# A change to a kernel

A Trainium2 kernel in raw Bass. Each change is traced through the code before it is run; then its result is given, and at the end why.

## The inputs

From the reference program:

~~~python
D_MODEL = 1024
BATCH = 1
SEQ = 512
DEPTH = 1
CTX_LEN = 256
GRID_W = 64
NORM_EPS = 1e-6
RW_HEAD = 64
RW_HEADS = D_MODEL // RW_HEAD
RW_DIM = RW_HEADS * RW_HEAD
RW_DECAY_LORA = 64
RW_AAA_LORA = 64
RW_GATE_LORA = 128
RW_GN_EPS = 64e-5
RW_COLS = 3 * RW_DIM + 2 * RW_DECAY_LORA + 2 * RW_AAA_LORA + RW_GATE_LORA
RW_SPLITS = (RW_DIM, 2 * RW_DIM, 3 * RW_DIM, 3 * RW_DIM + 2 * RW_DECAY_LORA, 3 * RW_DIM + 2 * RW_DECAY_LORA + 2 * RW_AAA_LORA)
SSM_DIM = 2 * D_MODEL
SSM_HEAD = 64
SSM_HEADS = SSM_DIM // SSM_HEAD
SSM_GROUPS = 4
SSM_HPG = SSM_HEADS // SSM_GROUPS
SSM_STATE = 128
SSM_CONV = 5
SSM_CHUNK = 128
SSM_BC = SSM_GROUPS * SSM_STATE
SSM_CONV_DIM = SSM_DIM + 2 * SSM_BC
SSM_COLS = SSM_DIM + SSM_CONV_DIM + 2 * SSM_HEADS
GATE_COLS = 2 * D_MODEL
N_IN = RW_COLS + SSM_COLS + GATE_COLS
IN_SPLITS = (RW_COLS, RW_COLS + SSM_COLS)
N_EXPERTS = 16
EXPERT_FF = 1024
EC_CAPACITY = 2
F32 = jnp.float32
DEPTH_2 = 2
N_MIXERS = 2
N_HGRN_LAYERS = DEPTH_2 // 2
def setup_inputs(seed=0):
    out = dict(first_inputs(seed))
    for name, value in second_inputs(seed + 1).items():
        if name != "x":
            out[name + "_2"] = value
    return out
def setup_inputs(seed=0):
    import zlib
    import numpy as np
    out = dict(_drawn_inputs(seed))
    spreads = {}
    factors = {'norm2_post': 8.0,
     'rw_w2': 3.039,
     'rw_a0': 3.124,
     'rw_ln_w': 6.165,
     'rw_ln_b': 5.531,
     'ssm_conv_b': 2.825,
     'ssm_d': 4.442,
     'ssm_norm': 4.393,
     'ctx_2': 3.279,
     'norm1_g_2': 4.995,
     'norm2_g_2': 2.816,
     'attn_q_gain_2': 8.0,
     'attn_k_gain_2': 8.0,
     'attn_sink_2': 8.0,
     'hgrn_o_gain_2': 8.0,
     'hgrn_lb_logits_2': 6.599,
     'ffn_conv_b_2': 8.0}
    for name, (base, spread) in spreads.items():
        noise = np.random.default_rng([zlib.crc32(name.encode()), seed]).standard_normal(out[name].shape)
        drawn = base * np.exp(spread * noise) if base else spread * noise
        out[name] = jnp.asarray(drawn.astype(out[name].dtype))
    for name, factor in factors.items():
        out[name] = (out[name] * factor).astype(out[name].dtype)
    return out
~~~

## The kernel

This version passes the check below. Parts that the changes do not touch are left out, as marked.

~~~python
from contextlib import ExitStack
import numpy as np
import concourse.bass as bass
from concourse import mybir
F32 = mybir.dt.float32
F32R = mybir.dt.float32r
ALU = mybir.AluOpType
ACT = mybir.ActivationFunctionType
AX = mybir.AxisListType.X
P = 128
BANK = 512
class Stage(ExitStack):
# ... lines 13 to 15 left out
    def sem(self, name):
        self.sems.append(self.nc.alloc_semaphore(name))
        return self.sems[-1]
# ... lines 19 to 27 left out
LAT, CTX = 512, 256
TOK = LAT + CTX
CH = 128
SHIFTED = LAT + 1 + CTX
PADDED = SHIFTED + 2
C_DECAY = float(np.exp(-0.5))
K_T, V_T, XW_T, XA_T, XBC_T, DT_T, R_T, XG_T, Z_T, GATE_T = 0, 8, 16, 17, 18, 42, 43, 51, 52, 68
def rwkv(nc, pt, loras, params, edges, consts, ya):
    w2, a2, g2 = loras
    TILES, LEVELS, RAW = KD, 7, TOK + 3
    ORDER = ((4, 5, 0, 1, 2, 3), (5, 4, 3, 2, 1, 0))
    PIECES = ((0, LAT, 0), (LAT, TOK, 1))
    BA, BR, KA, KR = 0, 24, 40, 64
    with Stage(nc) as ctx:
        def sb(n, shape, dt=F32):
            return ctx.enter_context(nc.sbuf_tensor(f"rw_{n}", shape, dt))
        def sem(n):
            return ctx.sem(f"rw_{n}")
        raw = sb("raw", [P, 3, RAW])
        small = sb("small", [P, 3, TOK])
        rk = sb("rk", [P, 2, TOK])
        val = sb("val", [P, 2, TOK])
        par, col, edge = sb("par", [P, 2, 16]), sb("col", [P, 2, 8]), sb("edge", [P, 8])
        edge_col = sb("edge_col", [P, 4])
        lora_w = sb("lora_w", [P, 2, 3, P])
        ident, blockones, centre = sb("ident", [P, CH]), sb("blockones", [P, CH]), sb("centre", [P, CH])
        tiny = sb("tiny", [P, 4])
        mask_g = sb("mask_g", [P, 2, 4, CH])
        mask_x = sb("mask_x", [P, LEVELS, 3, 64], mybir.dt.uint8)
        keep = sb("keep", [P, 6 * (CH + 1)])
        work = sb("work", [P, 4, 2, 6, CH + 1])
        halves = sb("halves", [P, 2, 2, TOK])
        kk, rstd = sb("kk", [P, TOK]), sb("rstd", [P, TOK])
        bonus = sb("bonus", [P, 2, LAT])
        ar = sb("ar", [P, 2, 6, 2, CH])
        bk = sb("bk", [P, 2, 2, 6, CH])
        mg = sb("mg", [P, 80, CH])
        vt, bkt = sb("vt", [P, 6, CH]), sb("bkt", [P, 6, 2, 2, CH])
        av = sb("av", [P, 2, 6, 2, CH])
        mt, g0 = sb("mt", [P, 4, 2, CH]), sb("g0", [P, 4, 2, CH])
        st, sf = sb("st", [P, 5, 2, CH]), sb("sf", [P, 2, CH])
        fac = sb("fac", [P, 2, 6])
        ys, yq, outp = sb("ys", [P, LAT]), sb("yq", [P, LAT]), sb("outp", [P, LAT])
        big = ctx.enter_context(nc.psum_tensor("rw_big", [P, 8, BANK], F32))
        flat = big[:].rearrange("p b n -> p (b n)")
        sig, run, up, down = (work[:, n] for n in range(4))
        aa, keff = halves[:, 0], halves[:, 1]
        bm, km = bk[:, 0], bk[:, 1]
        wu = bk[:].rearrange("p a d c n -> p (a d c n)").rearrange("p (c d w h k) -> p c d w h k", c=6, d=2, w=2, h=2)
        W_F = 4 * 2 * 6 * (CH + 1)
        H_F = 2 * 2 * TOK
        xs_at, xt_at = 0, 24 * CH
        def work_ap(off, dims):
            return bass.AP(work, off, [[W_F, P]] + dims)
        def split(lv):
            w = 1 << lv
            blocks = [[2 * w, 64 // w]] if w < 64 else []
            return blocks + ([[1, w]] if w > 1 or not blocks else [])
        def packed(lv):
            w = 1 << lv
            blocks = [[w, 64 // w]] if w < 64 else []
            return blocks + ([[1, w]] if w > 1 or not blocks else [])
        def t1_ap(buf, off, dims):
            return bass.AP(halves, buf * 8 * CH + off, [[H_F, P]] + dims)
        def bank(n):
            return big[:, n]
        def bank_ap(n, off, dims):
            return bass.AP(big, n * BANK + off, [[8 * BANK, P]] + dims)
        def slot(kind, d, c, h):
            return kind + d * (12 if kind in (BA, KA) else 8) + 2 * c + h
        T_BANK, X_BANK, XT_BANK, HOP, Y = (0, 1), (2, 3), (4, 5), 6, 7
        UNITS = [(lv, u) for lv in range(LEVELS) for u in range(3)]
        N_UNITS = len(UNITS)
        const_in, edge_in, raw_in, par_in = sem("const_in"), sem("edge_in"), sem("raw_in"), sem("par_in")
        cleared, edge_shifted, edge_done, shifted, centre_done, bonus_done = (sem(n) for n in ("cleared", "edge_shifted", "edge_done", "shifted", "centre_done", "bonus_done"))
# ... lines 103 to 112 stand in the diff
            @block.sync
            def _(sp):
                for dst, src in ((ident[:], consts["ident"]), (blockones[:], consts["blockones"]), (mask_x[:], consts["mask_x"]),
                                 (mask_g[:], consts["mask_g"].rearrange("p d (k n) -> p d k n", k=4)),
                                 (keep[:], consts["keep"].rearrange("p c n -> p (c n)")), (edge[:], edges)):
                    sp.dma_start(dst, src).then_inc(const_in, 16)
                def streams(n, row, count):
                    for a, b, o in PIECES[:count]:
                        yield raw[:, n, a + 1 + o:b + 1 + o], pt[row, :, a:b]
                sp.wait_ge(cleared, 1)
                for n, (row, count) in enumerate(((XW_T, 2), (XA_T, 2), (XG_T, 1))):
                    for dst, src in streams(n, row, count):
                        sp.dma_start(dst, src).then_inc(edge_in, 16)
                for i in range(TILES):
                    if i:
                        sp.wait_ge(shifted, i)
                    else:
                        sp.wait_ge(edge_shifted, 1)
                    for n, (row, count) in enumerate(((R_T, 1), (K_T, 2), (V_T, 2))):
                        for dst, src in streams(n, row + i, count):
                            sp.dma_start(dst, src).then_inc(raw_in, 16)
                    if i >= 2:
                        sp.wait_ge(out_done, i - 1)
                        sp.dma_start(ya[i - 2], outp[:]).then_inc(stored, 16)
                    sp.dma_start(par[:, i % 2], params[i]).then_inc(par_in, 16)
                    for n, w in enumerate((w2, a2, g2)):
                        sp.dma_start(lora_w[:, i % 2, n], w[:, i * P:(i + 1) * P]).then_inc(par_in, 16)
                for i in range(TILES - 2, TILES):
                    sp.wait_ge(out_done, i + 1)
                    sp.dma_start(ya[i], outp[:]).then_inc(stored, 16)
                sp.wait_ge(stored, 16 * TILES)
            @block.gpsimd
            def _(pool):
                pool.memset(raw[:], 0.0)
                pool.memset(tiny[:, 0:1], -1e-12)
                pool.memset(tiny[:, 1:2], 64e-5)
                pool.memset(tiny[:, 2:3], 1e-12)
                pool.drain().then_inc(cleared, 1)
                def weigh_centre(i):
                    s = i % 2
                    mu = par[:, s, 0:6].rearrange("p (n m) -> p n m", m=2)
                    pool.wait_ge(par_in, 64 * i + 64)
                    pool.tensor_tensor(col[:, s, 0:3], mu[:, :, 0], mu[:, :, 1], ALU.add)
                    pool.tensor_scalar(col[:, s, 7:8], par[:, s, 11:12], -1.0, 1.0, ALU.mult, ALU.add)
                    pool.drain()
                    pool.tensor_scalar(col[:, s, 0:3], col[:, s, 0:3], -1.0, 1.0, ALU.mult, ALU.add)
                    pool.drain()
                    pool.wait_ge(raw_in, 80 * i + 80)
                    for n in range(3):
                        for a, b, o in PIECES[:1 + (n > 0)]:
                            last = pool.tensor_scalar(shifted_part(s, n, a, b), raw[:, n, a + 1 + o:b + 1 + o], col[:, s, n:n + 1], None, ALU.mult)
# ... lines 164 to 169 stand in the diff
                    last.then_inc(eye_done, 1)
                    if i + 1 < TILES:
                        pool.wait_ge(bonus_done, i + 1)
                        weigh_centre(i + 1)
            @block.vector
            def _(dve):
                def edges_shift():
                    dve.wait_ge(const_in, 16 * 6)
                    e = edge[:].rearrange("p (n m) -> p n m", m=2)
                    dve.tensor_tensor(edge_col[:, 0:3], e[:, 0:3, 0], e[:, 0:3, 1], ALU.add)
                    dve.scalar_tensor_tensor(centre[:], blockones[:], -1.0 / 64, ident[:], ALU.mult, ALU.add)
                    dve.drain()
                    dve.tensor_scalar(edge_col[:, 0:3], edge_col[:, 0:3], -1.0, 1.0, ALU.mult, ALU.add)
                    dve.drain()
                    dve.wait_ge(edge_in, 16 * 5)
                    pieces = [(n, a, b, o) for n in range(3) for a, b, o in PIECES[:2 - n // 2]]
                    for n, a, b, o in pieces:
                        dve.tensor_scalar(small[:, n, a:b], raw[:, n, a + 1 + o:b + 1 + o], edge_col[:, n:n + 1], None, ALU.mult)
                    for m in range(2):
                        dve.drain()
                        for n, a, b, o in pieces:
                            last = dve.scalar_tensor_tensor(small[:, n, a:b], raw[:, n, a + 2 * m + o:b + 2 * m + o], edge[:, 2 * n + m:2 * n + m + 1],
                                                            small[:, n, a:b], ALU.mult, ALU.add)
                    last.then_inc(edge_shifted, 1)
                def shift_step(i, k):
                    m, q = divmod(k, 5)
                    s, n = i % 2, (q + 1) // 2
                    a, b, o = PIECES[q in (2, 4)]
                    if k == 0:
                        dve.wait_ge(centre_done, i + 1)
                    if k == 5:
                        dve.drain()
                    out = shifted_part(s, n, a, b)
                    step = dve.scalar_tensor_tensor(out, raw[:, n, a + 2 * m + o:b + 2 * m + o], par[:, s, 2 * n + m:2 * n + m + 1], out, ALU.mult, ALU.add)
                    if k == 9:
                        step.then_inc(shifted, 1)
                def hops(i):
                    for n in range(1, 5):
                        for d in range(2):
                            f = fac[:, d, ORDER[d][n]:ORDER[d][n] + 1]
                            dve.scalar_tensor_tensor(sf[:, d], st[:, n - 1, d], f, g0[:, n - 1, d], ALU.mult, ALU.add)
                        dve.drain()
                        dve.wait_ge(hop_ready, 4 * i + n)
                        for d in range(2):
                            f = fac[:, d, ORDER[d][n]:ORDER[d][n] + 1]
                            dve.scalar_tensor_tensor(st[:, n, d], big[:, HOP, (n % 2 * 2 + d) * CH:(n % 2 * 2 + d + 1) * CH], f, sf[:, d], ALU.mult, ALU.add)
                        dve.drain().then_inc(hop_done, 1)
                def readout(i, step):
                    s = i % 2
                    if step == 0:
                        dve.wait_ge(yr_done, i + 1)
                        dve.tensor_tensor(ys[:], bank(HOP), yq[:], ALU.mult).then_inc(cent_used, 1)
                    elif step == 1:
                        dve.drain()
                        dve.tensor_scalar(ys[:], ys[:], par[:, s, 13:14], par[:, s, 14:15], ALU.mult, ALU.add)
                    elif step == 2:
                        dve.wait_ge(bg_ready, i + 1)
                        dve.tensor_tensor(yq[:], bank(HOP), val[:, s, 0:LAT], ALU.mult)
                    elif step == 3:
                        dve.drain()
                        dve.tensor_tensor(ys[:], ys[:], yq[:], ALU.add)
                    else:
                        dve.drain()
                        if i:
                            dve.wait_ge(stored, 16 * i)
                        dve.tensor_tensor(outp[:], bank(Y), ys[:], ALU.mult).then_inc(out_done, 1)
                def prepare(i):
                    s = i % 2
                    dve.memset(sig[:, :, :, 0:1], 0.0)
                    dve.drain()
                    flat_of = lambda t, d: t[:, d].rearrange("p c n -> p (c n)")
                    for d in range(2):
                        dve.wait_ge(sig_done, 2 * i + d + 1)
                        dve.tensor_tensor_scan(flat_of(run, d), keep[:], flat_of(sig, d), 0.0, ALU.mult, ALU.add)
                    dve.drain()
                    for d in range(2):
                        dve.tensor_tensor(sig[:, d], run[:, d], run[:, d, :, 64:65].to_broadcast([P, 6, CH + 1]), ALU.subtract).then_inc(run_ready, 1)
                    for d in range(2):
                        dve.wait_ge(aa_done, 2 * i + d + 1)
# ... lines 249 to 259 stand in the diff
                    if i:
                        dve.wait_ge(y_ready, i)
                    for d in range(2):
# ... lines 263 to 279 stand in the diff
                        for h in range(2):
                            bank_j = bank(2 * d + h)
                            if c < 4:
                                out = bass.AP(mg, slot(BA, d, c, h) * CH, [[80 * CH, P], [40 * CH, 2], [(24 - 4 * d) * CH, 2], [1, CH]])
                                four = "p (a b n) -> p a b n"
                                dve.tensor_tensor(out, bank_j.rearrange(four, a=2, b=2), mask_g[:, d].rearrange("p (a b) n -> p a b n", b=2), ALU.mult).then_inc(g_masked, 1)
                            else:
                                out = bass.AP(mg, slot(BA, d, c, h) * CH, [[80 * CH, P], [40 * CH, 2], [1, CH]])
                                strict = mask_g[:, d].rearrange("p (a b) n -> p a b n", b=2)[:, :, 0]
                                dve.tensor_tensor(out, bank_j[:, 0:2 * CH].rearrange("p (a n) -> p a n", a=2), strict, ALU.mult).then_inc(g_masked, 1)
                def choose(out, data, lv, first):
                    mask = bass.AP(mask_x, lv * 192 + 64 * first, [[LEVELS * 192, P], [64, 2], [0, 4]] + packed(lv))
                    return dve.copy_predicated(out, mask, data)
                def update(i, n):
                    lv, u = UNITS[n]
                    w = 1 << lv
                    xs_out = work_ap(xs_at + u * 4 * CH, [[12 * CH + w, 2], [CH, 4]] + split(lv))
                    xt_out = work_ap(xt_at + u * 4 * CH + w, [[12 * CH - w, 2], [CH, 4]] + split(lv))
                    if u == 0:
                        dve.drain()
                    if lv == 0:
                        dve.wait_ge(t_ready, N_UNITS * i + n + 1)
                        choose(xs_out, bank_ap(T_BANK[n % 2], 0, [[256, 2], [64, 4]] + packed(lv)), lv, 0)
                        straight = bass.AP(mg, slot(BA, 0, 2 * u, 0) * CH + w, [[80 * CH, P], [12 * CH - w, 2], [CH, 4]] + split(lv))
                        choose(xt_out, straight, lv, 1).then_inc(x_updated, 1)
                        return
                    dve.wait_ge(xx_ready, 18 * i + n - 2)
                    if lv < LEVELS - 1:
                        choose(xs_out, bank_ap(X_BANK[n % 2], 0, [[256, 2], [64, 4]] + packed(lv)), lv, 0)
                    choose(xt_out, bank_ap(XT_BANK[n % 2], 0, [[256, 2], [64, 4]] + packed(lv)), lv, 1).then_inc(x_updated, 1)
                def post(i, c, d):
                    k = 2 * c + d
                    n = ORDER[d].index(c)
                    b = bank(2 + k % 4)
                    dve.wait_ge(post_ready, 12 * i + k + 1)
                    if 1 <= n < 5:
                        last = dve.tensor_tensor(mt[:, n - 1, d], b[:, 0:CH], blockones[:], ALU.mult)
                    if c < 4:
                        last = dve.tensor_tensor(ar[:, d, c, 1], b[:, CH:2 * CH], ar[:, d, c, 1], ALU.add)
                    if n < 5:
                        out = g0[:, n - 1, d] if n else st[:, 0, d]
                        last = dve.scalar_tensor_tensor(out, b[:, 2 * CH:3 * CH], fac[:, d, c:c + 1], blockones[:], ALU.mult, ALU.mult)
                    last.then_inc(post_done, 1)
                edges_shift()
                dve.wait_ge(cleared, 1)
                for k in range(10):
                    shift_step(0, k)
                for i in range(TILES):
                    if i:
                        dve.drain()
                        hops(i - 1)
                    prepare(i)
                    for c in range(6):
                        mask_products(i, c)
                        if c == 0:
                            dve.tensor_tensor(bonus[:, i % 2], keff[:, 0, 0:LAT], keff[:, 1, 0:LAT], ALU.add)
                        elif c == 1:
                            dve.scalar_tensor_tensor(bonus[:, i % 2], rk[:, 0, 0:LAT], par[:, i % 2, 12:13], bonus[:, i % 2], ALU.mult, ALU.mult).then_inc(bonus_done, 1)
                        if i and c:
                            readout(i - 1, c - 1)
                        elif not c:
                            dve.drain()
                    dve.wait_ge(eye_done, i + 1)
                    for n in range(N_UNITS):
                        update(i, n)
                        if i + 1 < TILES and 3 <= n < 13:
                            shift_step(i + 1, n - 3)
                    for c in range(6):
                        for d in range(2):
                            post(i, c, d)
                dve.drain()
                hops(TILES - 1)
                for step in range(5):
                    readout(TILES - 1, step)
            @block.scalar
            def _(act):
# ... lines 356 to 369 left out
                def prepare(i):
                    s = i % 2
                    act.wait_ge(shifted, i + 1)
                    act.activation(rstd[:], rk[:, 1], ACT.Square, scale=par[:, s, 10:11]).then_inc(sq_done, 1)
# ... lines 374 to 389 left out
                    for d in range(2):
                        act.wait_ge(run_ready, 2 * i + d + 1)
                        act.activation(up[:, d], sig[:, d], ACT.Exp, scale=-C_DECAY)
                        act.activation(down[:, d], sig[:, d], ACT.Exp, scale=C_DECAY).then_inc(decays_done, 1)
# ... lines 394 to 414 left out
                    act.wait_ge(t_ready, N_UNITS * i + n + 1)
                    if n >= 5:
                        act.wait_ge(xx_ready, 18 * i + n - 4)
                    act.copy(t1_ap(n % 2, 0, [[4 * CH + w, 2], [CH, 4]] + split(lv)),
                             bank_ap(T_BANK[n % 2], 0, [[256, 2], [64, 4]] + packed(lv))).then_inc(t_copied, 1)
                act.wait_ge(cleared, 1)
                act.wait_ge(const_in, 16 * 6)
                for i in range(TILES):
                    act.wait_ge(par_in, 64 * i + 64)
                    prepare(i)
                    for k in range(14):
                        evict_transposed(i, k)
                    for u in range(3):
                        copy_values(i, u)
                    for n in range(3, N_UNITS):
                        copy_t(i, n)
                    act.preload_act_table_set("sigmoid_and_others")
                    for c in range(6):
                        act.wait_ge(wu_ready, 6 * i + c + 1)
                        act.copy(wu[:, c].rearrange("p d w h k -> p (d w h k)"), bank(c % 2)).then_inc(wu_copied, 1)
                act.preload_act_table_set("natural_log_exp_and_others")
                y_copy(TILES - 1)
                y_square(TILES - 1)
                y_rstd(TILES - 1)
            @block.tensor
            def _(pe):
                HALF = ((0, 64), (64, 128))
                def lora(m, i, ready):
                    for a, b, _ in PIECES:
                        for d in range(2):
                            rows = slice(64 * d, 64 * d + 64)
                            last = pe.matmul(flat[:, 1024 * d + a:1024 * d + b], lora_w[rows, i % 2, m], small[rows, m, a:b], start=True, stop=True)
                    last.then_inc(ready, 1)
                def hop(i, n):
                    if n > 1:
                        pe.wait_ge(hop_done, 4 * i + n - 1)
                    for d in range(2):
                        last = pe.matmul(big[:, HOP, (n % 2 * 2 + d) * CH:(n % 2 * 2 + d + 1) * CH], mt[:, n - 1, d], st[:, n - 1, d], start=True, stop=True)
                    last.then_inc(hop_ready, 1)
                def outputs(i):
                    pe.wait_ge(hop_done, 4 * i + 4)
                    for c in range(4):
                        for d in range(2):
                            n = ORDER[d].index(c)
                            last = pe.matmul(big[:, Y, c * CH:(c + 1) * CH], st[:, n - 1, d], ar[:, d, c, 1], start=False, stop=c == 3 and d == 1)
                    last.then_inc(y_ready, 1)
                def centred(i):
                    pe.wait_ge(ys_done, i + 1)
                    pe.matmul(bank(HOP), centre[:], ys[:], start=True, stop=True).then_inc(cent_ready, 1)
                def variance(i):
                    pe.wait_ge(yq_done, i + 1)
                    pe.matmul(bank(Y), blockones[:], yq[:], start=True, stop=True).then_inc(var_ready, 1)
                def bonus_gate(i):
                    pe.wait_ge(cent_used, i + 1)
                    pe.wait_ge(yr_done, i + 1)
                    pe.matmul(bank(HOP), blockones[:], bonus[:, i % 2], start=True, stop=True)
                    pe.matmul(bank(Y), lora_w[:, i % 2, 2], small[:, 2, 0:LAT], start=True, stop=True).then_inc(bg_ready, 1)
                def prepare(i):
                    pe.wait_ge(par_in, 64 * i + 64)
                    if i:
                        pe.wait_ge(wu_copied, 6 * i)
                        pe.wait_ge(post_done, 12 * i)
                    lora(0, i, lw_ready)
                    if i:
                        hop(i - 1, 1)
                    pe.wait_ge(sq_done, i + 1)
                    for a, b, _ in PIECES:
                        last = pe.matmul(flat[:, 4 * BANK + a:4 * BANK + b], blockones[:], rstd[:, a:b], start=True, stop=True)
                    last.then_inc(norm_ready, 1)
                    if i:
                        hop(i - 1, 2)
                        hop(i - 1, 3)
                    pe.wait_ge(sig_done, 2 * i + 2)
                    lora(1, i, la_ready)
                    if i:
# ... lines 490 to 496 stand in the diff
                        pe.wait_ge(tr_copied, 14 * i + k - 1)
                    else:
                        pe.wait_ge(rstd_done, i + 1)
                    if k < 2:
                        sources = [val[:, i % 2, c * CH:(c + 1) * CH] for c in ((0, 1, 2, 3), (4, 5))[k]]
                    else:
                        d, c = divmod(k - 2, 6)
                        sources = [ar[:, d, c, 0], bm[:, d, c], km[:, d, c]]
                    for n, src in enumerate(sources):
                        last = pe.transpose(b[:, n * CH:(n + 1) * CH], src, ident[:])
                    last.then_inc(tr_ready, 1)
                def products(i, c):
                    for d in range(2):
                        if c:
                            pe.wait_ge(g_masked, 24 * i + 4 * c - 2 + 2 * d)
                        else:
                            pe.wait_ge(aa_done, 2 * i + 2)
                        width = 2 * CH if c < 4 else CH
                        for n, src in enumerate((bm, km)):
                            for h in range(2):
                                rows = slice(64 * h, 64 * h + 64)
                                moving = ar[rows, d, c].rearrange("p a n -> p (a n)")[:, 0:width]
                                last = pe.matmul(big[:, 2 * d + h, n * width:(n + 1) * width], src[rows, d, c], moving, start=True, stop=True)
                        last.then_inc(g_ready, 1)
                def matrices(u):
                    return [(d, 2 * u + q, h, (d * 4 + 2 * q + h) * 64) for d in range(2) for q in range(2) for h in range(2)]
                def in_halves(b, q, m, lv):
                    part = big[m[0]:m[1], b, q:q + 64]
                    return part if lv in (0, 6) else part.rearrange("p (x w) -> p x w", w=1 << lv)
                def left(i, n):
                    lv, u = UNITS[n]
                    if n == 0:
                        pe.wait_ge(g_masked, 24 * i + 24)
                        pe.wait_ge(eye_done, i + 1)
                    elif 2 <= n < 5:
                        pe.wait_ge(x_updated, N_UNITS * i + n - 1)
                    elif n >= 5:
                        pe.wait_ge(x_updated, N_UNITS * i + n - 2)
                        pe.wait_ge(t_copied, 18 * i + n - 4)
                    for d, c, h, q in matrices(u):
                        for m in HALF:
                            last = pe.matmul(in_halves(T_BANK[n % 2], q, m, lv), mg[:, slot(BA, d, c, h), m[0]:m[1]],
                                             work_ap(xs_at + ((d * 6 + c) * 2 + h) * CH + (d << lv), split(lv)), start=True, stop=True)
                    last.then_inc(t_ready, 1)
                def right(i, n):
                    lv, u = UNITS[n]
                    if n < 5:
                        pe.wait_ge(pv_copied, 3 * i + 3)
                        pe.wait_ge(tr_copied, 14 * i + 14)
                    else:
                        pe.wait_ge(x_updated, N_UNITS * i + n - 1)
                    pe.wait_ge(t_copied, 18 * i + n - 2)
                    for d, c, h, q in matrices(u):
                        t_at = (d * 4 + 2 * (c % 2) + h) * CH
                        x_at = xt_at + ((d * 6 + c) * 2 + h) * CH
                        for m in HALF:
                            if lv < LEVELS - 1:
                                pe.matmul(in_halves(X_BANK[n % 2], q, m, lv), work_ap(x_at + m[0], [[1, 64]]),
                                          t1_ap(n % 2, t_at + (d << lv), split(lv)), start=True, stop=True)
                        for m in HALF:
                            last = pe.matmul(in_halves(XT_BANK[n % 2], q, m, lv), t1_ap(n % 2, t_at + m[0], [[1, 64]]),
                                             work_ap(x_at + ((1 - d) << lv), split(lv)), start=True, stop=True)
                    last.then_inc(xx_ready, 1)
                def values(i, u):
                    if u == 2:
                        pe.wait_ge(pv_copied, 3 * i + 1)
                    for d, c, h, q in matrices(u):
                        for m in HALF:
                            last = pe.matmul(big[m[0]:m[1], X_BANK[u % 2], q:q + 64], mg[:, slot(KA, d, c, h), m[0]:m[1]], vt[:, c, 64 * h:64 * h + 64], start=True, stop=True)
                    last.then_inc(pv_ready, 1)
                def value_outputs(i):
                    if i:
                        pe.wait_ge(out_done, i)
                    for c in range(4):
                        for d in range(2):
                            for h in range(2):
                                pe.matmul(big[64 * h:64 * h + 64, Y, c * CH:(c + 1) * CH], vt[:, c, 64 * h:64 * h + 64], mg[:, slot(KR, d, c, h)],
                                          start=c == 0 and d == 0, stop=False)
                def solve(i, c):
                    if c >= 2:
                        pe.wait_ge(wu_copied, 6 * i + c - 1)
                    pe.wait_ge(x_updated, N_UNITS * i + 18 + c // 2 + 1)
                    for d in range(2):
                        for h in range(2):
                            for m in HALF:
                                out = bass.AP(big, m[0] * 8 * BANK + (c % 2) * BANK + d * 256 + h * 64, [[8 * BANK, 64], [CH, 2], [1, 64]])
                                last = pe.matmul(out, work_ap(xt_at + ((d * 6 + c) * 2 + h) * CH + m[0], [[1, 64]]),
                                                 av[:, d, c, h].rearrange("p (w k) -> p w k", w=2), start=True, stop=True)
                    last.then_inc(wu_ready, 1)
                def apply(i, c):
                    pe.wait_ge(wu_copied, 6 * i + c + 1)
                    for d in range(2):
                        k, n = 2 * c + d, ORDER[d].index(c)
                        b = 2 + k % 4
                        if k >= 4:
                            pe.wait_ge(post_done, 12 * i + k - 3)
                        else:
                            pe.wait_ge(x_updated, N_UNITS * i + N_UNITS)
                        w_all, u_all = (wu[:, c, d, a].rearrange("p h k -> p (h k)") for a in range(2))
                        if 1 <= n < 5:
                            for m in HALF:
                                last = pe.matmul(big[m[0]:m[1], b, 0:CH], w_all[:, m[0]:m[1]], bkt[:, c, d, 0], start=True, stop=True)
                        if c < 4:
                            for h in range(2):
                                pe.matmul(big[64 * h:64 * h + 64, b, CH:2 * CH], wu[:, c, d, 0, h], mg[:, slot(BR, d, c, h)], start=True, stop=True)
                            for h in range(2):
                                last = pe.matmul(big[64 * h:64 * h + 64, Y, c * CH:(c + 1) * CH], wu[:, c, d, 1, h], mg[:, slot(BR, d, c, h)], start=False, stop=False)
                        if n < 5:
                            for m in HALF:
                                pe.matmul(big[m[0]:m[1], b, 2 * CH:3 * CH], bkt[:, c, d, 1, m[0]:m[1]], vt[:, c], start=True, stop=False)
                            for m in HALF:
                                last = pe.matmul(big[m[0]:m[1], b, 2 * CH:3 * CH], bkt[:, c, d, 0, m[0]:m[1]], u_all, start=False, stop=True)
                        last.then_inc(post_ready, 1)
                pe.wait_ge(const_in, 16 * 6)
                pe.wait_ge(edge_done, 1)
                for i in range(TILES):
# ... lines 613 to 625 stand in the diff
                    for u in range(2):
                        values(i, u)
                    left(i, 2)
                    values(i, 2)
                    value_outputs(i)
                    left(i, 3)
                    for n in range(3, N_UNITS):
                        if n + 1 < N_UNITS:
                            left(i, n + 1)
                        right(i, n)
                    solve(i, 0)
                    for c in range(6):
                        if c < 5:
                            solve(i, c + 1)
                        apply(i, c)
                pe.wait_ge(wu_copied, 6 * TILES)
                pe.wait_ge(post_done, 12 * TILES)
                for n in range(1, 5):
                    hop(TILES - 1, n)
                outputs(TILES - 1)
                centred(TILES - 1)
                variance(TILES - 1)
                bonus_gate(TILES - 1)
ROWS, GRID = 8, 64
CONV = 5
CV_W = LAT + 2 + CTX + 4
CV_OUT = CV_W - 4
GH = 8
def ssm(nc, pt, dt_bias, a_log, d_skip, params, consts, u_out):
    with Stage(nc) as ctx:
        def sb(n, shape, dt=F32):
            return ctx.enter_context(nc.sbuf_tensor(f"ss_{n}", shape, dt))
        def sem(n):
            return ctx.sem(f"ss_{n}")
        NG = 4
        ident, tri, ones, one = sb("ident", [P, CH]), sb("tri", [P, 2, CH]), sb("ones", [P, CH]), sb("one", [P, 1])
        ident_r, mask_r = sb("ident_r", [P, CH], F32R), sb("mask_r", [P, 2, 4, CH], F32R)
        bias, alog, skip = sb("bias", [64, 1]), sb("alog", [P, 64]), sb("skip", [P, 32])
        par = sb("par", [P, NG * 6, 8])
        kinds = sb("kinds", [P, 7, 6, 2, 32])
        nat, raw = sb("nat", [P, 6, LAT]), sb("raw", [P, 6, CV_W])
        xs_c = sb("xs_c", [P, 4, CV_OUT])
        bc = sb("bc", [P, 2, 2, CV_OUT])
        ex = sb("ex", [P, 4, CV_OUT])
        z, ez = sb("z", [P, 4, LAT]), sb("ez", [P, 4, LAT])
        xtok, btok, cbt = sb("xtok", [P, 2, 6 * 512]), sb("btok", [P, 2, 6, CH]), sb("cbt", [P, 2, 4, CH])
        xw, xdt, xs = sb("xw", [P, 2, 512]), sb("xdt", [P, 2, 512]), sb("xs", [P, 2, 512])
        seg = sb("seg", [P, 4, 4, CH])
        h, hf, tmp = sb("h", [P, 2, 2, 512]), sb("hf", [P, 512]), sb("tmp", [P, 2, 512])
        ys = sb("ys", [P, 4, 512])
        dtf = xtok[0:64, 0, 0:3 * TOK].rearrange("p (k t) -> p k t", t=TOK)
        big = ctx.enter_context(nc.psum_tensor("ss_big", [P, 8, 512], F32))
        ROWS_B, INTER, STATE, TR = (4, 5), 6, 7, 7
        DT, DTA, CUM, ECUM, ETOT, WJ, NCUM = range(7)
        ORDER = ([4, 5, 0, 1, 2, 3], [5, 4, 3, 2, 1, 0])
        steps = [(n, d) for n in range(6) for d in range(2)]
        TURNS = 9
        names = ("const_in dt_in dt_ready dt_abs dtt_ready dtt_copied dta_ready cum_ready cums_done kinds_done masks_done pads group_in permuted tap_done conv_done "
                 "sig_done silu_done tr_ready tr_copied xw_done state_ready h_done inter_ready tmp_done row_ready exp_done g_done xdt_done xs_done skip_done "
                 "intra_ready tmp_used ys_copied ty_ready z_in z_sig out_done stored").split()
        S = {n: sem(n) for n in names}
        def heads(ap):
            return ap.rearrange("p (h n) -> p h n", n=64)
        def kind(k, c, d, g):
            return kinds[:, k, c, d, GH * g:GH * g + GH].unsqueeze(2).to_broadcast([P, GH, 64])
        def token_tile(ap, c):
            a = c * CH if c < 4 else LAT + 2 + (c - 4) * CH
            return ap[:, a:a + CH]
        def tile(g, t):
            return xs_c[:, t] if t < 4 else bc[:, g % 2, t - 4]
        def tiles(g, pair):
            return xs_c[:, 2 * pair:2 * pair + 2] if pair < 2 else bc[:, g % 2]
        def ex_tiles(pair):
            return ex[:, 2 * (pair % 2):2 * (pair % 2) + 2]
        def state_no(g, n, d):
# ... lines 701 to 1081 left out
        S = {n: ctx.sem(f"ro_{n}") for n in (
            "loaded logits maxed exped aff_done rows_ready slots_done cols_ready hot_done weighted_done ht_ready ht_copied xe_ready xe_copied sel_ready sel_copied stored").split()}
# ... lines 1084 to 1192 left out
        def sem(n):
            return ctx.sem(f"ex_{n}")
# ... lines 1195 to 1345 left out
        S = {n: ctx.sem(f"at_{n}") for n in (
            "const_in head_in0 head_in1 consts_done squares sums_ready rstd_logs rstd_done vt_copied normed turn_ready cos_done roped shared_done scores maxed exped den_done scaled "
            "pt_ready pt_copied pv_ready o_copied stored0 stored1").split()}
# ... lines 1349 to 1683 left out
def ffn_chain(nc, name, tokens, o_in, w_o, x_in, up, conv, down, x_out, gate_mod, first, second, tail=()):
# ... lines 1685 to 1689 left out
    units = [w_o[c] for c in range(KD)] + [up[c] for c in range(2 * FT)]
    for c in range(KD):
        units += [down[c][:, 0:SPLIT], down[c][:, SPLIT:FT]]
# ... lines 1693 to 1702 left out
        def sem(n):
            return ctx.sem(f"{name}_{n}")
# ... lines 1705 to 2001 left out
        def sem(n):
            return ctx.sem(f"{name}_{n}")
# ... lines 2004 to 2249 left out
        def sem(n):
            return ctx.sem(f"{name}_{n}")
# ... lines 2252 to 2436 left out
def hgrn(nc, hp, lb_logits, gain, consts, out):
    LEVELS = 7
    ORDER = ((4, 5, 0, 1, 2, 3), (5, 4, 3, 2, 1, 0))
    with Stage(nc) as ctx:
        def sb(n, shape, dt=F32):
            return ctx.enter_context(nc.sbuf_tensor(f"hg_{n}", shape, dt))
        def sem(n):
            return ctx.sem(f"hg_{n}")
# ... lines 2445 to 2490 left out
        with nc.Block() as block:
# ... lines 2492 to 2594 left out
            def _(dve):
# ... lines 2596 to 2616 left out
                def decayed(i):
                    s = i % 2
                    chunks = lambda ap: ap.rearrange("p d (c n) -> p d c n", n=CH)
                    dve.wait_ge(exp_done, FILLS * i + 4)
                    dve.tensor_tensor(kd[:, :, 0:4], chunks(kqk[:, s, 0:3:2]), dec[:, s, :, 0:4, 1], ALU.mult)
                    dve.tensor_tensor(kd[:, :, 4:6], chunks(kc[:, s]), dec[:, s, :, 4:6, 1], ALU.mult).then_inc(kd_done, 1)
# ... lines 2623 to 2826 left out
        sem = lambda n: ctx.sem(f"{name}_{n}")
# ... lines 2828 to 2948 left out
FF = 2816
# ... lines 2950 to 2994 left out
def layouts(i):
# ... lines 2996 to 3049 left out
    for n in range(2):
        up = i["ffn_w_up_2"][n].reshape(KD, P, 2, FF // P, P)
        a[f"ffn_w_up_{n}"] = up.transpose(3, 2, 1, 0, 4).reshape(2 * FF // P, P, KD, P)
# ... lines 3053 to 3065 left out
~~~

## The check

Each version is built for the chip and then run in the instruction-level simulator with its race detector on. The run must end, and the outputs must be finite and agree with the reference within bounds. A version can fail by a data race, a semaphore race, a deadlock, NaN or inf, wrong values, a read of memory that it has not written, or a refusal by the build. The simulator fills memory that was never written with NaN and refuses most reads of bytes that still belong to an earlier tile.

## Change 1, to the kernel above

~~~diff
--- before.py
+++ after.py
@@ -103,10 +103,14 @@
         sq_done, lw_ready, sig_done, la_ready, aa_done = (sem(n) for n in ("sq_done", "lw_ready", "sig_done", "la_ready", "aa_done"))
         norm_ready, rstd_done, run_ready, decays_done, ops_ready = (sem(n) for n in ("norm_ready", "rstd_done", "run_ready", "decays_done", "ops_ready"))
         g_ready, g_masked, tr_ready, tr_copied, eye_done = (sem(n) for n in ("g_ready", "g_masked", "tr_ready", "tr_copied", "eye_done"))
+        keff_done, km_done = sem("keff_done"), sem("km_done")
         t_ready, t_copied, xx_ready, x_updated = (sem(n) for n in ("t_ready", "t_copied", "xx_ready", "x_updated"))
         pv_ready, pv_copied, wu_ready, wu_copied, post_ready, post_done = (sem(n) for n in ("pv_ready", "pv_copied", "wu_ready", "wu_copied", "post_ready", "post_done"))
         hop_ready, hop_done, y_ready, ys_done, cent_ready, yq_done = (sem(n) for n in ("hop_ready", "hop_done", "y_ready", "ys_done", "cent_ready", "yq_done"))
         var_ready, yr_done, cent_used, bg_ready, out_done, stored = (sem(n) for n in ("var_ready", "yr_done", "cent_used", "bg_ready", "out_done", "stored"))
+        chunks = lambda ap: ap.rearrange("p (c n) -> p c n", n=CH)
+        def key_decay(d):
+            return (down[:, 0, :, 1:], up[:, 1, :, 0:CH])[d]
         def shifted_part(s, n, a, b):
             return rk[:, n, a:b] if n < 2 else val[:, s, a:b]
         with nc.Block() as block:
@@ -164,6 +168,10 @@
                     last.then_inc(centre_done, 1)
                 weigh_centre(0)
                 for i in range(TILES):
+                    pool.wait_ge(keff_done, i + 1)
+                    for d in range(2):
+                        pool.wait_ge(decays_done, 2 * i + d + 1)
+                        pool.tensor_tensor(km[:, d], chunks(keff[:, d]), key_decay(d), ALU.mult).then_inc(km_done, 1)
                     pool.wait_ge(ops_ready, 2 * i + 2)
                     for n in range(6):
                         last = pool.tensor_copy(work_ap(n * 8 * CH, [[CH, 8], [1, CH]]), ident[:].unsqueeze(1).to_broadcast([P, 8, CH]))
@@ -249,11 +257,11 @@
                         dve.tensor_scalar(keff[:, d], aa[:, d], par[:, s, 11:12], col[:, s, 7:8], ALU.mult, ALU.add)
                     dve.drain()
                     for d in range(2):
-                        dve.tensor_tensor(keff[:, d], keff[:, d], rk[:, 1], ALU.mult)
+                        last = dve.tensor_tensor(keff[:, d], keff[:, d], rk[:, 1], ALU.mult)
+                    last.then_inc(keff_done, 1)
                     dve.wait_ge(rstd_done, i + 1)
                     dve.scalar_tensor_tensor(kk[:], rk[:, 1], par[:, s, 10:11], rstd[:], ALU.mult, ALU.mult)
                     dve.drain()
-                    chunks = lambda ap: ap.rearrange("p (c n) -> p c n", n=CH)
                     for d in range(2):
                         dve.scalar_tensor_tensor(bm[:, d], chunks(kk[:]), -1.0, chunks(aa[:, d]), ALU.mult, ALU.mult)
                     dve.drain()
@@ -263,17 +271,15 @@
                         dve.wait_ge(decays_done, 2 * i + d + 1)
                         r_e = (up[:, 0, :, 1:], down[:, 1, :, 0:CH])[d]
                         a_e = (up[:, 0, :, 0:CH], down[:, 1, :, 1:])[d]
-                        k_e = (down[:, 0, :, 1:], up[:, 1, :, 0:CH])[d]
                         dve.tensor_tensor(ar[:, d, :, 0], chunks(kk[:]), a_e, ALU.mult)
                         dve.tensor_tensor(ar[:, d, 0:4, 1], chunks(rk[:, 0, 0:LAT]), r_e[:, 0:4], ALU.mult)
-                        dve.tensor_tensor(km[:, d], chunks(keff[:, d]), k_e, ALU.mult)
                         if d == 0:
                             dve.tensor_tensor(fac[:, 0, 0:3], up[:, 0, 0:3, CH], down[:, 0, 1:4, 0], ALU.mult)
                             dve.tensor_tensor(fac[:, 0, 4:5], up[:, 0, 4, CH:], down[:, 0, 5, 0:1], ALU.mult)
                             dve.tensor_tensor(fac[:, 0, 5:6], up[:, 0, 5, CH:], down[:, 0, 0, 0:1], ALU.mult)
                         else:
                             dve.tensor_tensor(fac[:, 1, 1:6], down[:, 1, 1:6, 0], up[:, 1, 0:5, CH], ALU.mult)
-                        dve.tensor_tensor(bm[:, d], bm[:, d], k_e, ALU.mult).then_inc(ops_ready, 1)
+                        dve.tensor_tensor(bm[:, d], bm[:, d], key_decay(d), ALU.mult).then_inc(ops_ready, 1)
                 def mask_products(i, c):
                     for d in range(2):
                         dve.wait_ge(g_ready, 12 * i + 2 * c + d + 1)
@@ -490,7 +496,6 @@
                         hop(i - 1, 4)
                         outputs(i - 1)
                         centred(i - 1)
-                        variance(i - 1)
                 def transposes(i, k):
                     b = bank(4 + k % 2)
                     if k >= 2:
@@ -613,13 +618,17 @@
                     prepare(i)
                     for k in range(8):
                         if k == 2:
+                            if i:
+                                variance(i - 1)
                             pe.wait_ge(ops_ready, 2 * i + 1)
+                            pe.wait_ge(km_done, 2 * i + 1)
                         transposes(i, k)
                     pe.wait_ge(ops_ready, 2 * i + 2)
+                    pe.wait_ge(km_done, 2 * i + 2)
                     for c in range(6):
                         products(i, c)
                         transposes(i, 8 + c)
-                        if i and c == 1:
+                        if i and c == 2:
                             bonus_gate(i - 1)
                     for n in range(2):
                         left(i, n)
~~~

### Trace

1. The hunks, in order.
 - Hunk 1: new semaphores `keff_done`, `km_done`; `chunks` moves up to `rwkv` scope; new `key_decay(d)` over `down[:,0]`, `up[:,1]`.
 - Hunk 2: Pool computes `km[:, d]` ahead of its identity copies into `work`, incrementing `km_done` twice per tile.
 - Hunk 3: the second `keff` multiply increments `keff_done`.
 - Hunk 4: DVE loses its `km` multiply; `bm` uses `key_decay`.
 - Hunk 5: `variance(i - 1)` leaves PE `prepare`.
 - Hunk 6: `variance` sits at `k == 2` of the transposes; PE waits on `km_done` beside `ops_ready`; `bonus_gate` moves from `c == 1` to `c == 2`.

2. Names and operands. `up`, `down`, `keff`, `km` are defined before use, and `last` is local to DVE `prepare`. `km[:, d]`, `chunks(keff[:, d])` and both decay slices are [128, 6, 128] fp32 in SBUF, all from partition 0. No operand is in PSUM, so Pool may take them. The increments sit on compute instructions and are 1 each.

3. Are Pool's inputs written? `keff` is finished by the multiply that carries `keff_done`, after a drain. The d=0 multiply is earlier on the DVE, which the Trainium skill (PSUM page) calls a strict FIFO queue. The multiplies run over the same partitions with no overlap in output, and the existing `last.then_inc(edge_shifted, 1)` signals a group likewise. For tile 0 Pool waits for `keff_done` 1, then `decays_done` 1 and 2; for tile 3, 4 then 7 and 8; for tile 7, 8 then 15 and 16. `decays_done` follows both `up[:, d]` and `down[:, d]` on ACT, the same wait that guarded the DVE `km`.

4. Can Pool overwrite live bytes in `km`? `wu` is another view of `bk`, so the last readers are PE `apply(i-1, c)`. DVE reaches `prepare(i)` only after `post(i-1, 5, 1)`, which waits `post_ready` at 12*(i-1)+12. The last increment is on the final matmul of k=11 (n = `ORDER[1].index(5)` = 0, so the `u_all` matmul). PE matmuls complete in program order, as the skill's TensorE page states, so all `wu` reads are over. `keff_done` comes later on DVE, carrying that order to Pool. ACT's `wu` writes precede through `wu_copied`.

5. Are `km` reads ordered? Transposes k=2..7 are d=0, c=0..5, behind `km_done` 2i+1. Products and k=8..13 follow `km_done` 2i+2. At tile 0 the values are 1 and 2; at tile 7, 15 and 16. Pool's sixteen increments meet those exactly.

6. Can the inputs be overwritten while Pool reads? `keff` is `halves` elements 1536 to 3071. `t1` buffer 1 covers 1024 to 2047, hence an overlap. ACT's `copy_t` waits `t_ready`, which PE raises in `left`, after it waited on `km_done` 2i+2. That read is closed. `up` and `down` span `work` 3096 to 6191, and Pool's own `tensor_copy(work_ap(n * 8 * CH...` writes 0 to 6143. Here the later writer is the same Pool engine.

7. Is that last write-after-read safe without a drain? The GPSIMD page warns that one Q7 core may run ahead while others still handle the earlier instruction. The hazard concerns partitions of a different core. Here every read and write stays on its own partition, since both access patterns cover 128 partitions in dim 0, so each core reads its 16 before it writes them. Besides, `pool.wait_ge(ops_ready, 2 * i + 2)` stands between. The DVE readers of `work` are closed by that same wait; the new Pool read has only Pool's order within a core.

8. Does removing DVE `km` remove a wait? None belonged to it. The `y_ready` wait before it guards `ar`, which remains on DVE. Pool's `km` write does not touch `ar`. The drain before the `bm` multiply stays too.

9. Can Pool stall the ring? Pool's tile i waits on DVE `keff_done`, which depends on `aa_done` from ACT and the shifted data of tile i. Those came from `weigh_centre(i)`, issued by Pool before tile i's `km`. `ops_ready` on DVE needs nothing new from Pool. `centre_done` for i+1 is only wanted in DVE `shift_step`, after `eye_done`. No cycle appears.

10. `variance(i-1)` for i=1: it now follows `transposes(1, 0)` and `(1, 1)`, which need `rstd_done` 2. It then waits `yq_done` 1, writes bank 7 and raises `var_ready` 1. Would ACT demand `var_ready` before raising `rstd_done`? That order is in lines 374 to 389, which are left out. By its data `rstd` needs only `norm_ready`, raised early in PE `prepare`, while the output chain needs `outputs` at its end; nothing printed requires the reverse order. `yq_done` was formerly met before any transpose, so no new dependency of `yq_done` on evictions exists. This stays open, but no printed line shows a cycle.

11. `bonus_gate(i-1)` after `c == 2`: it waits `cent_used` i and `yr_done` i. DVE raises `cent_used` in `readout(i-1, 0)` at its c=1, after `mask_products(i, 1)`, fed by `products(i, 1)`, already issued. DVE asks for `bg_ready` in step 2, at its c=3, after `mask_products(i, 3)`, while PE issues the gate before `products(i, 3)`. The wait there for `g_masked` 24i+10 is met before DVE step 2. No cycle.

12. Banks. Products use 0 to 3, transposes 4 and 5, variance 7, the gate 6 and 7. Gate writes follow `cent_used` and `yr_done`; `value_outputs` still waits `out_done` i. The delayed variance keeps `yq_done`, after ACT's copy of Y.
 - The last tile uses the unchanged tail, so `var_ready` totals 8.

13. Weighing. No fault is found in the printed lines. The riskiest new access is Pool's write of `km` over `wu`; `pool.wait_ge(keff_done, i + 1)` behind the DVE `post_ready` waits closes it. The remaining doubt is the unprinted ACT order, which could give a deadlock at tile 1. The forecast is a pass.

Verdict before the run: it passes the check (chance of passing: 81 in 100).

### Result

The version failed with a data race.

~~~text
RaceCondition: Single-core race (core 0)
WRITE(rw_work) without proper synchronization with prior op READ(rw_work) which is Pool instruction #61, but this WRITE is only synchronized with Pool instructions through #59.
Prior Instruction I-5480 :  PL TensorTensor wait:S[rw_decays_done]>=2 out=[dt.float32@rw_bk_set+2304:[[3072, 128], [1, 768]]] in=[dt.float32@rw_halves_set+2304:[[3072, 128], [1, 768]], dt.float32@rw_work_set+3870:[[6192, 128], [129, 6], [1, 128]]] op=AluOpType.mult  update:S[rw_km_done]++1
Current Instruction I-5485 :  PL TensorCopy out=[dt.float32@rw_work_set+3072:[[6192, 128], [1, 1024]]] in=[dt.float32@rw_ident_set:[[128, 128], [0, 8], [1, 128]]] 
~~~

## Why change 1 failed

Another version passed the same check. Against the failing version:

~~~diff
--- before.py
+++ after.py
@@ -172,6 +172,7 @@
                     for d in range(2):
                         pool.wait_ge(decays_done, 2 * i + d + 1)
                         pool.tensor_tensor(km[:, d], chunks(keff[:, d]), key_decay(d), ALU.mult).then_inc(km_done, 1)
+                    pool.drain()
                     pool.wait_ge(ops_ready, 2 * i + 2)
                     for n in range(6):
                         last = pool.tensor_copy(work_ap(n * 8 * CH, [[CH, 8], [1, CH]]), ident[:].unsqueeze(1).to_broadcast([P, 8, CH]))
~~~

The message names Pool's d=1 multiply `pool.tensor_tensor(km[:, d], chunks(keff[:, d]), key_decay(d), ALU.mult)`. `key_decay(1)` is `up[:, 1, :, 0:CH]`, which starts at element 2·1548 + 774 = 3870 of `work` and ends at 4642. The later write is Pool's own identity copy with n = 3, at 3·8·128 = 3072, covering 3072 to 4095. They share 3870 to 4095.

Only `pool.wait_ge(ops_ready, 2 * i + 2)` stands between. DVE raises `ops_ready` and never waits on `km_done`, so that wait says nothing about Pool's multiply; "only synchronized with Pool instructions through #59" fits this. The deciding rule comes from the message: Pool's issue order alone does not count as completion of its earlier instruction.

Before the change, DVE made the `km` multiply ahead of the `bm` multiply that raises `ops_ready`, so the same wait covered the read.

The added `pool.drain()` makes both multiplies finish before any copy. That also covers the d=0 read, elements 4645 to 5417, against copies n = 4 and 5. It cures the order that the check demands.

A chip is probably unharmed (not run): both instructions start at partition 0 and span 128, so each core reads and writes its own 16 partitions, and the Trainium skill's GPSIMD page has a core start the next instruction once its share is finished.

On a chip. Only the checker objects to this; by the code and the pages no harm to the result on a chip follows (not run).

The trace in hindsight. Step 7 met the exact pair and closed it wrongly: "so each core reads its 16 before it writes them." That argues about the chip's cores; it assumed that the race detector accepts Pool's order within a core. Its second support, that the `ops_ready` wait "stands between", fails because DVE's increments no longer follow the `km` multiply and its read of `work`.

Step 6 had the spans right, 3096 to 6191 against 0 to 6143, yet leaned on "the same Pool engine". The printed `weigh_centre` would have raised the doubt: it puts `pool.drain()` between consecutive Pool instructions on `col[:, s, 0:3]`, over the same partitions.

Step 8, "None belonged to it", missed that the removed DVE multiply was the read that `ops_ready` covered. Step 13 therefore named the wrong riskiest access: the `km` write over `wu`, not the read of `work`. The counts in steps 5 and 11 hold. The deadlock doubt of step 10 does not occur: the repaired version keeps the moved `variance` and passes.

To carry over. When an operation moves to another engine, recheck every wait that covered its reads: a semaphore raised by the old engine no longer does, unless that engine has first waited for the moved operation, directly or through another engine. If the overwriting instruction is on the new engine itself, look for a drain or a wait that covers the moved operation, directly or through another engine.
